# A change to a kernel

A Trainium2 kernel in raw Bass. Each change is traced through the code before it is run; then its result is given, and at the end why.

## The inputs

From the reference program:

~~~python
D_MODEL = 1024
BATCH = 1
SEQ = 512
DEPTH = 2
HEAD_DIM = 64
N_HEADS_DIL = 6
N_HEADS_DSA = 4
N_HEADS_MLA = 6
MIX_WIDTH = (N_HEADS_DIL + N_HEADS_DSA + N_HEADS_MLA) * HEAD_DIM
DILATIONS = ((128, 1), (512, 4), (2048, 16))
IDX_HEADS = 8
IDX_DIM = 64
DSA_TOPK = 256
Q_BLOCK = 128
MLA_Q_RANK = 256
MLA_KV_RANK = 128
MLA_NOPE = 64
MLA_ROPE = 32
MLA_V = 64
ROPE_THETA = 10000.0
N_BUCKETS = 32
MAX_DISTANCE = 2048
N_BIAS_HEADS = N_HEADS_DIL + N_HEADS_DSA
N_EXPERTS = 64
TOP_K = 8
EXPERT_FF = 256
SHARED_FF = 256
ROUTED_SCALE = 2.5
MOE_BLOCK = 128
DN_ALPHA = (2 * DEPTH) ** 0.25
DN_BETA = (8 * DEPTH) ** -0.25
LN_EPS = 1e-5
RMS_EPS = 1e-6
IN_SIZES = (
    N_HEADS_DIL * HEAD_DIM, N_HEADS_DIL * HEAD_DIM, N_HEADS_DIL * HEAD_DIM,
    N_HEADS_DSA * HEAD_DIM, N_HEADS_DSA * HEAD_DIM, N_HEADS_DSA * HEAD_DIM,
    IDX_HEADS * IDX_DIM, IDX_DIM, IDX_HEADS,
    MLA_Q_RANK, MLA_KV_RANK, MLA_ROPE,
)
VALUE_SEGMENTS = (2, 5)
IN_WIDTH = sum(IN_SIZES)
~~~

The reference program's inputs, by name, type and shape:

~~~text
x: float32 [1, 512, 1024]
positions: int32 [1, 512]
w_in: float32 [2, 1024, 2920]
mla_q_norm: float32 [2, 256]
mla_w_uq: float32 [2, 256, 576]
mla_kv_norm: float32 [2, 128]
mla_w_ukv: float32 [2, 128, 768]
w_out: float32 [2, 1024, 1024]
ln1_g: float32 [2, 1024]
ln1_b: float32 [2, 1024]
router_w: float32 [2, 1024, 64]
router_bias: float32 [2, 64]
exp_w1: float32 [2, 64, 1024, 256]
exp_w3: float32 [2, 64, 1024, 256]
exp_w2: float32 [2, 64, 256, 1024]
sh_w1: float32 [2, 1024, 256]
sh_w3: float32 [2, 1024, 256]
sh_w2: float32 [2, 256, 1024]
ln2_g: float32 [2, 1024]
ln2_b: float32 [2, 1024]
rel_bias: float32 [32, 10]
~~~

## The kernel

This version passes the check below. Parts that the changes do not touch are left out, as marked.

~~~python
import math
from contextlib import ExitStack
import numpy as np
import concourse.bass as bass
import concourse.mybir as mybir
from concourse.alu_op_type import AluOpType as ALU
F32 = mybir.dt.float32
I32 = mybir.dt.int32
F32R = mybir.dt.float32r
BF16 = mybir.dt.bfloat16
ACT = mybir.ActivationFunctionType
AX = mybir.AxisListType
P = 128
D, SEQ, DEPTH = 1024, 512, 2
NT = SEQ // P
KD = D // P
HD = 64
H_DIL, H_DSA, H_MLA = 6, 4, 6
# ... lines 19 to 21 left out
RQ, RKV, NOPE, ROPE = 256, 128, 64, 32
MQ = NOPE + ROPE
N_BUCKETS, MAX_DISTANCE = 32, 2048
NE, TOPK, FF, SFF = 64, 8, 256, 256
ROUTED_SCALE = 2.5
ALPHA = (2 * DEPTH) ** 0.25
# ... lines 28 to 32 left out
CAP = P
MAX_PASSES = -(-SEQ // CAP)
# ... lines 35 to 38 left out
PART = 8
# ... lines 40 to 56 left out
SPAN = P + SEQ - 1
# ... lines 58 to 96 left out
def _named(ctx, nc, names):
    return {n: ctx.enter_context(nc.semaphore(n)) for n in names.split()}
# ... lines 99 to 112 left out
def _setup(nc, d, sb):
    with ExitStack() as ctx:
        S = _named(ctx, nc, "consts_in x_in table_in positions_in bias_psum bias_row bias_row_out flip0_in flip1_in flip2_in flip3_in flip4_in mask_in bias_turned bias_out bias_stored "
                            "angle quarter sines numbers first_in")
# ... lines 117 to 128 left out
        ps = ctx.enter_context(nc.psum_tensor("ps_bias", [P, 2, 512], F32))
        ps_f = [ctx.enter_context(nc.psum_tensor(f"ps_flip{i}", [P, 512], F32)) for i in range(4)]
        half = (SPAN + 1) // 2
        x_in = d["x"].rearrange("o (t p) m -> p (o t) m", p=P)
        with nc.Block() as block:
            @block.sync
            def _(sp):
# ... lines 136 to 161 left out
            def _(pool):
                pool.sem_inc(sb["out_stored"], 16 * NT)
            @block.tensor
            def _(pe):
                pe.wait_ge(S["table_in"], 48)
                for c in range(2):
                    pe.matmul(ps[0:10, c, 0:half], raw[:], onehot[:, c * half:(c + 1) * half],
                              start=True, stop=True).then_inc(S["bias_psum"], 1)
                pe.wait_ge(S["consts_in"], 32)
                for h in range(10):
                    if h % 2 == 0:
                        pe.wait_ge(S[f"flip{h // 2}_in"], 16)
                    if h >= 4:
                        pe.wait_ge(S["bias_out"], h - 3)
                    pe.matmul(ps_f[h % 4][:], once[:, 0:P], flipped[:, h, :], start=True, stop=True
                              ).then_inc(S["bias_turned"], 1)
            @block.vector
            def _(dve):
# ... lines 180 to 186 left out
                dve.tensor_copy(sb["number"][:], once[:, P:P + CAP]).then_inc(S["numbers"], 1)
                dve.tensor_copy(sb["ones"][:], once[:, P + CAP:]).then_inc(S["numbers"], 1)
# ... lines 189 to 195 left out
                steps = 1 + NT
# ... lines 197 to 217 left out
            def _(act):
                act.wait_ge(S["quarter"], 1)
                act.activation(sb["rope"][:], ang[:], ACT.Sin).then_inc(S["sines"], 1)
                for h in range(10):
                    act.wait_ge(S["bias_turned"], h + 1)
                    act.copy(bias[:, h, :], ps_f[h % 4][:]).then_inc(S["bias_out"], 1)
# ... lines 224 to 239 left out
def _projections(nc, d, sb, l):
# ... lines 241 to 248 left out
    with ExitStack() as ctx:
        S = _named(ctx, nc, "w_in w_hi w_lo xT_lo small_in unit_made unit_out rel_used "
                            "squares mean_squares root latent_ready dve_step q_roped k_roped pool_step kr_zero rest_zero")
# ... lines 252 to 272 left out
        ps = [ctx.enter_context(nc.psum_tensor(f"pp{i}", [P, 512], F32)) for i in range(BANKS1)]
        x_sb = sb["x"]
# ... lines 275 to 281 left out
        with nc.Block() as block:
            @block.sync
            def _(sp):
                w = d["w_in"][bass.ds(l, 1)].rearrange("o (p k) c -> p (o k) c", k=KD)
                def chunk(c):
                    if c >= 2:
                        sp.wait_ge(S["w_lo"], c)
                    c0, n = CHUNKS[c]
                    sp.dma_start(wbuf[:, :, 0:n], w[:, :, c0:c0 + n]).then_inc(S["w_in"], 16)
                chunk(1)
                sp.dma_start(g_q[:], d["mla_q_norm"][bass.ds(l, 1)].rearrange("o (j p) -> p (o j)", p=P), allow_slow_non_contiguous=True).then_inc(S["small_in"], 16)
                sp.dma_start(g_kv[:], d["mla_kv_norm"][bass.ds(l, 1)].rearrange("o (j p) -> p (o j)", p=P), allow_slow_non_contiguous=True).then_inc(S["small_in"], 16)
                sp.dma_start(w_uq[:], d["mla_w_uq"][bass.ds(l, 1)].rearrange("o (j p) c -> p (o j) c", p=P)).then_inc(S["small_in"], 16)
                sp.dma_start(w_ukv[:].rearrange("p h a c -> p (h a c)"),
                             d["mla_w_ukv"][bass.ds(l, 1)].rearrange("o p c -> p (o c)")).then_inc(S["small_in"], 16)
                for c in range(2, len(CHUNKS)):
                    if c == len(CHUNKS) - 1:
                        sp.wait_ge(sb["out_stored"], (l + 1) * (16 * NT))
                    chunk(c)
            @block.tensor
            def _(pe):
                waited = set()
                for u, x in enumerate(units):
# ... lines 305 to 316 left out
                    elif kind in ("rest", "dv", "sv"):
                        t = x[-1]
                        n = CHUNKS[c][1]
                        rows = slice(t * P, (t + 1) * P)
# ... lines 321 to 328 left out
                    elif kind in ("ik", "iq", "dqk", "sqk"):
                        m = x[1] % 2 if kind != "ik" else 0
                        cols = slice(m * P, (m + 1) * P)
# ... lines 332 to 375 left out
            def halves(c):
# ... lines 377 to 383 left out
            def _(act):
# ... lines 385 to 454 left out
            def _(dve):
                steps = 0
                def step(i):
                    nonlocal steps
                    i.then_inc(S["dve_step"], 1)
                    steps += 1
                    dve.wait_ge(S["dve_step"], steps)
# ... lines 462 to 515 left out
            def _(pool):
                steps = 0
                def step(i):
                    nonlocal steps
                    i.then_inc(S["pool_step"], 1)
                    steps += 1
                    pool.wait_ge(S["pool_step"], steps)
                half = ROPE // 2
# ... lines 524 to 542 left out
def _attention(nc, d, sb, l):
    heads = ([("mla", h) for h in range(H_MLA)] + [("dil", h) for h in range(H_DIL)]
             + [("dsa", h) for h in range(H_DSA)])
    column = {"dil": 0, "dsa": H_DIL, "mla": H_DIL + H_DSA}
    units = [(kind, h, i) for kind, h in heads for i in range(NT)]
    NU = len(units)
    NS, NP, NTB = 3, 3, 2
    PADS = 4
    with ExitStack() as ctx:
        S = _named(ctx, nc, "scores_made logits_out probs_out turned probsT_out heads_made head_out "
                            "pen_added recips w_out_in bias_in pad_zero q_padded")
# ... lines 554 to 562 left out
        ps_t = [ctx.enter_context(nc.psum_tensor(f"ps_t{i}", [P, 512], F32)) for i in range(NTB)]
# ... lines 564 to 569 left out
        def q_of(kind, h, i):
            cols = slice(i * P, (i + 1) * P)
# ... lines 572 to 589 left out
        with nc.Block() as block:
            @block.sync
            def _(sp):
                sp.dma_start(bias[:], d["bias_tiles"]).then_inc(S["bias_in"], 16)
                sp.dma_start(sb["w_out"][:], d["w_out"][bass.ds(l, 1)].rearrange("o (p k) c -> p (o k) c", k=KD)
                             ).then_inc(S["w_out_in"], 16)
                sp.wait_ge(S["w_out_in"], 16)
            @block.tensor
            def _(pe):
# ... lines 599 to 633 left out
            def _(dve):
# ... lines 635 to 660 left out
            def _(act):
# ... lines 662 to 678 left out
            def _(pool):
# ... lines 680 to 704 left out
NORM_SEMS = "row_sum mean variance variance_eps deviation inverse centred"
# ... lines 706 to 711 left out
def _norm_mean(dve, S, st, t):
    dve.wait_ge(S["row_sum"], t + 1)
    dve.tensor_scalar(st[:, 1, t:t + 1], st[:, 0, t:t + 1], -1.0 / D, None, ALU.mult).then_inc(S["mean"], 1)
# ... lines 715 to 718 left out
def _norm_variance(dve, S, st, t):
    dve.wait_ge(S["variance"], t + 1)
    dve.tensor_scalar(st[:, 3, t:t + 1], st[:, 2, t:t + 1], 1.0 / D, LN_EPS, ALU.mult, ALU.add).then_inc(S["variance_eps"], 1)
def _norm_scale(dve, S, st, shift, out, t, done):
    dve.wait_ge(S["deviation"], t + 1)
    dve.reciprocal(st[:, 4, t:t + 1], st[:, 3, t:t + 1]).then_inc(S["inverse"], 1)
    dve.wait_ge(S["inverse"], t + 1)
# ... lines 726 to 735 stand in the diff
        w_out, w_out_hi, w_out_lo = sb["w_out"], sb["w_out_hi"], sb["w_out_lo"]
        r = T("r", [P, 2, D])
        junk = T("junk3", [P, D], BF16)
        st = T("st3", [P, 5, NT])
        gain, shift = T("gain1", [P, D]), T("shift1", [P, D])
        x1T = T("x1T", [P, KD, SEQ])
# ... lines 742 to 746 left out
        left, gate, place = sel, e, sel
        top8 = T("top8r", [P, NT, 8])
        gsum = T("gsum", [P, 2, NT])
        cnt = T("cnt", [P, MAX_PASSES])
        ps = lambda name, shape: ctx.enter_context(nc.psum_tensor(name, shape, F32))
# ... lines 752 to 756 left out
        ident, earlier, ones = sb["ident"][:], square[:, 0:P], square[:, P:2 * P]
        x_sb, o_sb = sb["x"], sb["o"]
        up_bank = [flat_a[:, 0:512], flat_a[:, 512:1024], ps_mix[:, 0:512], ps_mix[:, 512:1024]]
        hot, index, expert_gate = sb["hot"], sb["index"], sb["gate"]
        number, absent = sb["number"][:], sb["ones"]
        with nc.Block() as block:
            @block.sync
            def _(sp):
# ... lines 765 to 788 left out
            def _(pool):
                pool.memset(sb["rows"][:], 0.0).then_inc(S["rows_cleared"], 1)
                pool.wait_ge(S["rows_cleared"], 1)
                pool.wait_ge(S["x1_out"], 16 * NT)
                for k in range(FIRST):
                    pool.wait_ge(S["index_ready"], k + 1)
                    pool.indirect_dma_start(sb["rows"][0:CAP, k, :], None, d["x1_rows"],
                                            bass.IndirectOffsetOnAxis(ap=index[0:CAP, k, 0:1], axis=0),
                                            bounds_check=SEQ - 1, oob_is_err=False).then_inc(S[f"rows{k}_in"], 16)
                for k in range(FIRST):
                    pool.wait_ge(S[f"rows{k}_in"], 16)
            @block.tensor
            def _(pe):
# ... lines 802 to 808 left out
                def mix(t):
# ... lines 810 to 812 left out
                    for k in range(KD):
# ... lines 814 to 816 left out
                        for c in range(2):
                            out, cols = ps_mix[:, c * 512:(c + 1) * 512], slice(c * 512, (c + 1) * 512)
# ... lines 819 to 851 left out
                def pick(k):
                    pe.wait_ge(S["hot_ready"], k + 1)
                    pe.wait_ge(S["tokens"], 3)
                    if k >= 2:
                        pe.wait_ge(S["index_ready"], k - 1)
                    out = flat_x[0:CAP, (k % 2) * 512:(k % 2) * 512 + PART]
                    for t in range(NT):
                        pe.matmul(out, hot[:, k % 2, t, :], sb["parts"][:, t, k, :], start=(t == 0), stop=False)
                    pe.matmul(out, absent[:, 0:CAP], absent[:, CAP:CAP + PART], start=False, stop=True
                              ).then_inc(S["picked_made"], 1)
# ... lines 862 to 891 left out
            def _(act):
# ... lines 893 to 923 left out
            def _(dve):
                steps = 0
                def step(i):
                    nonlocal steps
                    i.then_inc(S["route_step"], 1)
                    steps += 1
                    dve.wait_ge(S["route_step"], steps)
# ... lines 931 to 993 left out
                posm = sb["posm"]
# ... lines 995 to 997 left out
                def hots(k):
                    if k >= 2:
                        dve.wait_ge(S["picked_made"], k - 1)
                    dve.tensor_tensor(hot[:, k % 2], number.unsqueeze(1).to_broadcast([P, NT, CAP]),
                                      posm[:, :, k:k + 1].to_broadcast([P, NT, CAP]), ALU.is_equal).then_inc(S["hot_ready"], 1)
                def indices(k):
                    dve.wait_ge(S["picked_made"], k + 1)
                    got = flat_x[0:CAP, (k % 2) * 512:(k % 2) * 512 + PART]
                    dve.tensor_reduce(expert_gate[0:CAP, k:k + 1], got[:, GATES:GATES + 3], AX.X, ALU.add)
                    with nc.allow_low_precision(reason="sums of two whole numbers below 2**14"):
                        dve.tensor_reduce(index[0:CAP, k, :], got[:, 0:GATES].rearrange("p (v q) -> p v q", q=2),
                                          AX.X, ALU.add).then_inc(S["index_ready"], 1)
                def gated(m):
                    dve.wait_ge(S["silu_out"], m + 1)
                    dve.wait_ge(S["up_made"], 2 * m + 2)
                    dve.tensor_tensor(act_out[:, m, :], up_bank[m + 2], act_out[:, m, :], ALU.mult).then_inc(S["gated"], 1)
# ... lines 1014 to 1017 left out
                indices(1)
                hots(3)
                gated(0)
                indices(2)
                step(dve.tensor_reduce(cnt[:, 0:1], ps_c[:, 0:NE], AX.X, ALU.max))
                step(dve.tensor_scalar(cnt[:, 1:2], cnt[:, 0:1], float(CAP), 1.0, ALU.is_gt, ALU.add))
# ... lines 1024 to 1067 stand in the diff
def _load_up(sp, d, sb, l, e, landed):
    up = _expert_weights(d)[0]
    for j in range(2):
        sp.dma_start(sb["w13"][e][:, j], up[j][bass.ds(l * NE + e, 1)].rearrange("o p k f -> p (o k) f")).then_inc(landed, 16)
def _load_down(sp, d, sb, l, e, landed):
    down = _expert_weights(d)[1]
    sp.dma_start(sb["w2"][e], down[bass.ds(l * NE + e, 1)].rearrange("o p j c -> p (o j) c")).then_inc(landed, 16)
# ... lines 1075 to 1086 stand in the diff
        w2, w2_lo = sb["w2"] + [w2_last[:]], sb["w2_lo"] + [w2_last_lo[:]]
        w13_hi = T("w13_hi", [P, 2, KD, FF], F32R)
        w2_hi = T("w2_hi", [P, 2, 2, D], F32R)
        hot, index, gate = sb["hot"], sb["index"], sb["gate"]
        rows = sb["rows"]
        chunk = sb["w_chunk"][:].rearrange("p k c -> p (k c)")
        silu = chunk[:, 0:2 * FF].rearrange("p (s c) -> p s c", s=2)
        hidden = silu
        rowsT_hi, rowsT_lo = T("rowsT_hi", [P, 2, KD, CAP], F32R), T("rowsT_lo", [P, 2, KD, CAP], F32R)
        hiddenT_hi, hiddenT_lo = T("hiddenT_hi", [P, 2, 2, CAP], F32R), T("hiddenT_lo", [P, 2, 2, CAP], F32R)
        y = [T("y", [P, D])[:], chunk[:, 2 * FF:2 * FF + D]]
        ps = lambda name, shape: ctx.enter_context(nc.psum_tensor(name, shape, F32))
        ps_up = [ps(f"ps_up{i}", [P, 2, FF]) for i in range(2)]
        ps_t, ps_y = ps("ps_t", [P, KD, P]), ps("ps_y", [P, D])
        ps_h, ps_p = ps("ps_h", [P, 4, P]), ps("ps_p", [P, 512])
        ident = sb["ident"][:]
        ident_cap = sb["ident"][0:CAP, 0:CAP]
# ... lines 1104 to 1115 stand in the diff
                        sp.dma_start(w13[x.slot][:, 0], w1[e].rearrange("o p k f -> p (o k) f")).then_inc(S[f"up{x.slot}_in"], 16)
                        sp.dma_start(w13[x.slot][:, 1], w3[e].rearrange("o p k f -> p (o k) f")).then_inc(S[f"up{x.slot}_in"], 16)
                    if x.has(-SLOTS):
# ... lines 1119 to 1133 stand in the diff
                    pool.wait_ge(S["index_ready"], x.n - FIRST + 1)
                    if x.n_at_least(SLOTS):
                        pool.wait_ge(S["rows_turned"], x.n - SLOTS + 1)
                    pool.sem_inc(S["dma_turns"], 1)
                    pool.indirect_dma_start(rows[0:CAP, x.slot, :], None, d["x1_rows"],
                                            bass.IndirectOffsetOnAxis(ap=index[0:CAP, x.step, 0:1], axis=0),
                                            bounds_check=SEQ - 1, oob_is_err=False).then_inc(S[f"rows{x.slot}_in"], 16)
                def put(x):
                    pool.wait_ge(S["y_made"], x.n + 1)
                    pool.sem_inc(S["dma_turns"], 1)
                    pool.indirect_dma_start(d["y_rows"], bass.IndirectOffsetOnAxis(ap=index[0:CAP, x.step, 1:2], axis=0),
                                            y[x.slot % 2][0:CAP, :], None, bounds_check=PLACES - 1, oob_is_err=False
                                            ).then_inc(S[f"y{x.slot % 2}_out"], 16)
# ... lines 1147 to 1160 stand in the diff
                    b = x.slot % 2
                    if x.n_at_least(FIRST + 1):
                        pe.wait_ge(S["hot_ready"], x.n - FIRST)
                        pe.wait_ge(S["index_ready"], x.n - FIRST)
                    for t in range(NT):
                        mm = pe.matmul(ps_p[0:CAP, 0:PART], hot[:, b, t, :],
                                       sb["parts"][:, t, bass.ds(x.expert, 1), :].rearrange("p o v -> p (o v)"),
                                       start=(t == 0), stop=False)
                    mm = pe.matmul(ps_p[0:CAP, 0:PART], ones[:, 0:CAP], ones[:, CAP:CAP + PART], start=False, stop=True)
                    mm.then_inc(S["picked_made"], 1)
                def turn_rows(x):
                    if x.n_at_least(FIRST):
                        pe.wait_ge(S[f"rows{x.slot}_in"], 16 * (x.times(SLOTS) - (1 if x.slot < FIRST else 0)))
# ... lines 1174 to 1177 left out
                    mm.then_inc(S["rows_turned"], 1)
                def up(x, part):
# ... lines 1180 to 1193 left out
                    mm.then_inc(S["up_made" if part else "half_made"], 1)
                def turn_hidden(x):
                    b = x.slot % 2
                    pe.wait_ge(S["hidden_ready"], x.n + 1)
                    if x.has(-1):
                        pe.wait_ge(S["hidden_lo"], x.n)
# ... lines 1200 to 1202 left out
                def down(x):
                    b = x.slot % 2
                    pe.wait_ge(S["dn_lo"], x.n + 1)
                    pe.wait_ge(S["hidden_lo"], x.n + 1)
                    if x.has(-1):
                        pe.wait_ge(S["y_made"], x.n)
                    for c in range(2):
                        for j in range(2):
                            y_out, cols = ps_y[0:CAP, c * 512:(c + 1) * 512], slice(c * 512, (c + 1) * 512)
                            hi, lo = hiddenT_hi[:, b, j, :], hiddenT_lo[:, b, j, :]
                            w_hi, w_lo = w2_hi[:, b, j, cols], w2_lo[x.slot][:, j, cols]
                            pe.matmul(y_out, hi, w_hi, start=(j == 0), stop=False)
                            pe.matmul(y_out, hi, w_lo, start=False, stop=False)
                            mm = pe.matmul(y_out, lo, w_hi, start=False, stop=(j == 1))
# ... lines 1217 to 1223 stand in the diff
                    up(x, 1)
                    if x.has(1):
# ... lines 1226 to 1243 stand in the diff
                        dve.wait_ge(S[f"y{x.slot % 2}_out"], 16 * (x + -LAP).times(2))
                    dve.tensor_reduce(gate[0:CAP, x.step:x.step + 1], ps_p[0:CAP, GATES:GATES + 3], AX.X, ALU.add)
# ... lines 1246 to 1255 stand in the diff
                    dve.tensor_tensor(hidden[0:CAP, b, :], ps_up[b][0:CAP, 1, :], silu[0:CAP, b, :], ALU.mult
                                      ).then_inc(S["hidden_ready"], 1)
                def up_lo(x, half):
                    k = slice(HALF * half, HALF * half + HALF)
                    dve.wait_ge(S["up_hi_b" if half else "up_hi_a"], x.n + 1)
                    dve.tensor_tensor(w13_lo[x.slot][:, :, k, :], w13[x.slot][:, :, k, :], w13_hi[:, :, k, :].bitcast(F32),
                                      ALU.subtract).then_inc(S["up_lo_b" if half else "up_lo_a"], 1)
# ... lines 1263 to 1266 left out
                def rows_lo(x):
                    b = x.slot % 2
                    for half, k in enumerate((slice(0, HALF), slice(HALF, KD))):
                        dve.wait_ge(S["rows_hi_b" if half else "rows_hi_a"], x.n + 1)
# ... lines 1271 to 1273 left out
                def hidden_lo(x):
                    b = x.slot % 2
                    dve.wait_ge(S["hidden_hi"], x.n + 1)
                    dve.tensor_tensor(hiddenT_lo[:, b], ps_h[:, 0:2, 0:CAP], hiddenT_hi[:, b].bitcast(F32), ALU.subtract
                                      ).then_inc(S["hidden_lo"], 1)
                up_lo(Turn(0, 0), 0)
# ... lines 1280 to 1289 stand in the diff
                        up_lo(x + 1, 0)
                    hide(x)
                    if x.has(1):
# ... lines 1293 to 1299 stand in the diff
                def up_hi(x, half):
                    k = slice(HALF * half, HALF * half + HALF)
                    if not half and x.has(-SLOTS):
                        act.wait_ge(S[f"up{x.slot}_in"], 32 * (x.times(SLOTS) - 1))
                    if x.has(-1):
                        act.wait_ge(S["up_made" if half else "half_made"], x.n)
                    act.copy(w13_hi[:, :, k, :], w13[x.slot][:, :, k, :]).then_inc(S["up_hi_b" if half else "up_hi_a"], 1)
                def dn_hi(x):
                    if x.has(-EARLY_DOWN):
                        act.wait_ge(S[f"dn{x.slot}_in"], 16 * (x.times(SLOTS) - (1 if x.slot < EARLY_DOWN else 0)))
                    if x.has(-2):
                        act.wait_ge(S["down_made"], x.n - 1)
                    act.copy(w2_hi[:, x.slot % 2], w2[x.slot]).then_inc(S["dn_hi"], 1)
                def rows_hi(x):
                    b = x.slot % 2
                    act.wait_ge(S["rows_turned"], x.n + 1)
                    if x.has(-2):
                        act.wait_ge(S["up_made"], x.n - 1)
                    act.copy(rowsT_hi[:, b, 0:HALF, :], ps_t[:, 0:HALF, 0:CAP]).then_inc(S["rows_hi_a"], 1)
                    act.copy(rowsT_hi[:, b, HALF:KD, :], ps_t[:, HALF:KD, 0:CAP]).then_inc(S["rows_hi_b"], 1)
                def hidden_hi(x):
                    act.wait_ge(S["hidden_turned"], x.n + 1)
                    if x.has(-2):
                        act.wait_ge(S["down_made"], x.n - 1)
                    act.copy(hiddenT_hi[:, x.slot % 2], ps_h[:, 0:2, 0:CAP]).then_inc(S["hidden_hi"], 1)
                def gates(x):
                    act.wait_ge(S["up_made"], x.n + 1)
                    if x.has(-2):
                        act.wait_ge(S["hidden_turned"], x.n - 1)
                    act.activation(silu[0:CAP, x.slot % 2, :], ps_up[x.slot % 2][0:CAP, 0, :], ACT.Silu).then_inc(S["silu_out"], 1)
                def scaled(x):
                    act.wait_ge(S["down_made"], x.n + 1)
                    if x.n_at_least(FIRST):
                        act.wait_ge(S["index_ready"], x.n - FIRST + 1)
                    if x.has(-2):
                        act.wait_ge(S[f"y{x.slot % 2}_out"], 16 * (x.times(2) - 1))
                    act.activation(y[x.slot % 2][0:CAP, :], ps_y[0:CAP, :], ACT.Copy, scale=gate[0:CAP, x.step:x.step + 1]
                                   ).then_inc(S["y_made"], 1)
# ... lines 1338 to 1340 left out
                def step(x):
                    if x.has(1):
                        up_hi(x + 1, 0)
                    if x.has(-1):
                        hidden_hi(x + -1)
                    gates(x)
                    if x.has(1):
                        rows_hi(x + 1)
                        up_hi(x + 1, 1)
# ... lines 1350 to 1372 stand in the diff
        with nc.Block() as block:
# ... lines 1374 to 1421 stand in the diff
                    _norm_squares(act, S, r[:, t % 2, :], st, junk, t)
# ... lines 1423 to 1432 stand in the diff
                        rest(t + 1)
                    dve.wait_ge(S["half_summed"], t + 1)
                    dve.wait_ge(S["summed"], t + 1)
                    dve.scalar_tensor_tensor(out=r[:, t % 2, :], in0=half[:, t % 2, :], scalar=1.0, in1=ps[t][:, :],
# ... lines 1437 to 1445 stand in the diff
        _restart(nc, S)
def trunk(nc, d, out):
    with ExitStack() as ctx:
        T = lambda name, shape, dt=F32: ctx.enter_context(nc.sbuf_tensor(name, shape, dt))
        d["x1_rows"] = nc.dram_tensor("x1_rows", [SEQ, D], F32).ap()
        d["y_rows"] = nc.dram_tensor("y_rows", [PLACES, D], F32).ap()
        d["bias_rows"] = nc.dram_tensor("bias_rows", [10, SPAN + 1], F32).ap()
        d["bias_tiles"] = nc.dram_tensor("bias_tiles", [P, 10, SEQ], F32).ap()
# ... lines 1454 to 1460 stand in the diff
        with nc.Fori(0, DEPTH) as l:
            with ExitStack() as kept:
                with ExitStack() as routed:
                    right = lambda name, shape, dt=F32: routed.enter_context(nc.sbuf_tensor(name, shape, dt, side="right"))
                    with ExitStack() as mixer:
                        M = lambda name, shape: mixer.enter_context(nc.sbuf_tensor(name, shape, F32))
# ... lines 1467 to 1471 left out
                        sb |= {"posm": right("posm", [P, NT, NE]), "hot": right("hot", [P, 2, NT, CAP], BF16),
                               "index": right("index", [P, LAP, 2], I32), "gate": right("gate", [P, LAP])}
                        right("region", [P, NT * D + KD * D])
                        at = nc.sbuf_top
                        view = lambda name, shape, dt, offset: nc.alloc_sbuf_tensor_at(name, shape, dt, offset=at + offset)
                        behind = NT * D * 4
                        sb |= {"o": view("o_sb", [P, NT, D], F32, 0), "w_out": view("w_out_sb", [P, KD, D], F32, behind)}
# ... lines 1479 to 1484 stand in the diff
                        sb["w2_next" + name] = view("w2_next" + name, w2_next, dt, 0)
                    w13 = _two_views(nc, routed, "w13", [P, 2, 2, KD, FF])
                    w2 = _two_views(nc, routed, "w2_first", [P, 2, D])
                    for name, up, down in zip(("", "_lo"), w13, w2):
                        sb["w13" + name] = [up[:, 0], up[:, 1], sb["w13_next" + name][:, 0], sb["w13_next" + name][:, 1]]
                        sb["w2" + name] = [down[:], sb["w2_next" + name][:, 0], sb["w2_next" + name][:, 1]]
# ... lines 1491 to 1501 stand in the diff
            def _(sp):
                sp.wait_ge(sb["out_stored"], 16 * NT * (DEPTH + 1))
_INS = ["x", "positions", "w_in", "mla_q_norm", "mla_w_uq", "mla_kv_norm", "mla_w_ukv", "w_out", "ln1_g", "ln1_b",
        "router_w", "router_bias", "exp_w1", "exp_w3", "exp_w2", "sh_w1", "sh_w3", "sh_w2", "ln2_g", "ln2_b", "rel_bias"]
# ... lines 1506 to 1516 left out
~~~

## The check

Each version is built for the chip and then run in the instruction-level simulator with its race detector on. The run must end, and the outputs must be finite and agree with the reference within bounds. A version can fail by a data race, a semaphore race, a deadlock, NaN or inf, wrong values, a read of memory that it has not written, or a refusal by the build. The simulator fills memory that was never written with NaN and refuses most reads of bytes that still belong to an earlier tile.

## Change 1, to the kernel above

~~~diff
--- before.py
+++ after.py
@@ -726,10 +726,12 @@
     dve.wait_ge(S["centred"], t + 1)
     dve.scalar_tensor_tensor(out=out, in0=out, scalar=st[:, 4, t:t + 1], in1=shift[:], op0=ALU.mult, op1=ALU.add
                              ).then_inc(done, 1)
+LAP = 8
+SLOTS = 4
 def _mix_and_route(nc, d, sb, l):
     with ExitStack() as ctx:
         S = _named(ctx, nc, NORM_SEMS + " norm_in small_in shared_in oT_made oT_out mixed mix_read x1_ready x1_out x1T_made x1T_out "
-                            "logits_made exps up_made silu_out gated out_hi out_lo oT_low rows_cleared scaled hot_ready picked_made index_ready "
+                            "logits_made exps up_made silu_out gated out_hi out_lo oT_low rows_cleared hot_ready picked_made index_ready "
                             "rows0_in rows1_in rows2_in ahead_in mask_ready pos_made route_step tables square_in tokens")
         T = lambda name, shape, dt=F32: ctx.enter_context(nc.sbuf_tensor(name, shape, dt))
         oT_hi, oT_lo = T("oT_hi", [P, 2, KD, P], F32R), sb["oT_lo"]
@@ -1024,44 +1026,37 @@
                 for q in range(2, MAX_PASSES):
                     step(dve.scalar_tensor_tensor(out=cnt[:, q:q + 1], in0=cnt[:, 0:1], scalar=float(q * CAP),
                                                   in1=cnt[:, q - 1:q], op0=ALU.is_gt, op1=ALU.add))
-                step(dve.tensor_copy(sb["passes"][:], cnt[:, MAX_PASSES - 1:MAX_PASSES]))
+                step(dve.tensor_scalar(cnt[:, 0:1], cnt[:, MAX_PASSES - 1:MAX_PASSES], float(NE // LAP), -float(NE // LAP), ALU.mult, ALU.add))
+                step(dve.tensor_copy(sb["laps_more"][:], cnt[:, 0:1]))
                 gated(1)
                 dve.wait_ge(S["gated"], 2)
-                dve.wait_ge(S["x1_out"], 16 * NT)
-                dve.wait_ge(S["x1T_made"], NT)
                 dve.wait_ge(S["hot_ready"], FIRST + 1)
-                for t in range(NT):
-                    o = dve.tensor_scalar(x_sb[:, t, :], x_sb[:, t, :], ALPHA, None, ALU.mult)
-                o.then_inc(S["scaled"], 1)
-                dve.wait_ge(S["scaled"], 1)
+                step(dve.tensor_scalar(posm[:, :, 0:FIRST + 1], posm[:, :, 0:FIRST + 1], float(CAP), None, ALU.subtract))
         _restart(nc, S)
-LAP = 8
-SLOTS = 4
 class Turn:
-    def __init__(self, lap, step):
-        self.lap, self.step = lap, step
+    def __init__(self, lap, step, final=False):
+        self.lap, self.step, self.final = lap, step, final
         self.n = lap * LAP + step
         self.slot = step % SLOTS
         self.known = isinstance(lap, int)
-        self.expert = self.n % NE if self.known else self.n
+        self.expert = self.n % NE
     def __add__(self, k):
         s = self.step + k
         return Turn(self.lap + s // LAP, s % LAP)
     def n_at_least(self, k):
         return not self.known or self.n >= k
     def has(self, k):
-        return not self.known or 0 <= self.n + k < NE
+        return self.n + k >= 0 if self.known else not self.final or self.step + k < LAP
     def times(self, slots):
         return self.lap * (LAP // slots) + self.step // slots + 1
-def _laps(eng, step):
+def _laps(eng, last, step):
     for s in range(LAP):
         step(Turn(0, s))
-    with eng.Fori(1, NE // LAP - 1) as lap:
+    with eng.Fori(1, last) as lap:
         for s in range(LAP):
             step(Turn(lap, s))
     for s in range(LAP):
-        step(Turn(NE // LAP - 1, s))
-LAST = Turn(NE // LAP - 1, LAP - 1)
+        step(Turn(last, s, final=True))
 def _expert_weights(d):
     up = [d[name].rearrange("l e (p k) f -> (l e) p k f", k=KD) for name in ("exp_w1", "exp_w3")]
     return up, d["exp_w2"].rearrange("l e (p j) c -> (l e) p j c", j=2)
@@ -1075,12 +1070,12 @@
 FIRST = 3
 EARLY_DOWN = 3
 EARLY = (2 * SLOTS + EARLY_DOWN) * 16
-def _experts(nc, d, sb, l):
+def _experts(nc, d, sb, l, last):
     with ExitStack() as ctx:
         S = _named(ctx, nc, "up0_in up1_in up2_in up3_in dn0_in dn1_in dn2_in dn3_in hot_ready picked_made index_ready "
                             "rows0_in rows1_in rows2_in rows3_in rows_turned rows_hi_a rows_hi_b rows_lo up_hi_a up_lo_a up_hi_b up_lo_b dn_hi dn_lo "
                             "half_made up_made silu_out hidden_ready hidden_turned "
-                            "hidden_hi hidden_lo down_made y_made y0_out y1_out shifted dma_turns ahead_in")
+                            "hidden_hi hidden_lo down_made shared_made y_made y0_out y1_out shifted dma_turns tail_in")
         T = lambda name, shape, dt=F32: ctx.enter_context(nc.sbuf_tensor(name, shape, dt))
         w2_last, w2_last_lo = _two_views(nc, ctx, "w2_last", [P, 2, D])
         w13, w13_lo = sb["w13"], sb["w13_lo"]
@@ -1104,12 +1099,13 @@
         number, ones = sb["number"][:], sb["ones"]
         posm = sb["posm"]
         HALF = KD // 2
+        LAST = Turn(last, LAP - 1)
         with nc.Block() as block:
             @block.sync
             def _(sp):
                 (w1, w3), w2d = _expert_weights(d)
                 def load(x):
-                    e = bass.ds(l * NE + x.n, 1)
+                    e = bass.ds(l * NE + x.expert, 1)
                     if x.has(-SLOTS):
                         sp.wait_ge(S["up_made"], x.n - SLOTS + 1)
                     if x.has(-SLOTS):
@@ -1119,15 +1115,12 @@
                         sp.wait_ge(S["down_made"], x.n - SLOTS + 1)
                     if x.has(-EARLY_DOWN):
                         sp.dma_start(w2[x.slot], w2d[e].rearrange("o p j c -> p (o j) c")).then_inc(S[f"dn{x.slot}_in"], 16)
-                _laps(sp, load)
-                sp.wait_ge(S["rows_turned"], NE)
-                for e in range(SLOTS):
-                    sp.wait_ge(S["up_made"], NE - SLOTS + e + 1)
-                    _load_up(sp, d, sb, l, e, S["ahead_in"])
-                    if e:
-                        sp.wait_ge(S["down_made"], NE - SLOTS + e)
-                        _load_down(sp, d, sb, l, e - 1, S["ahead_in"])
-                sp.wait_ge(S["ahead_in"], EARLY)
+                _laps(sp, last, load)
+                sp.wait_ge(S["rows_turned"], LAST.n + 1)
+                sp.dma_start(rows[:, 0:2], d["sh_w2"][bass.ds(l, 1)].rearrange("o (m p) c -> p (o m) c", p=P)).then_inc(S["tail_in"], 16)
+                for k, name in ((2, "ln2_g"), (3, "ln2_b")):
+                    sp.dma_start(rows[:, k, :], d[name][bass.ds(l, 1)].to_broadcast([P, D])).then_inc(S["tail_in"], 16)
+                sp.wait_ge(S["tail_in"], 48)
             @block.gpsimd
             def _(pool):
                 def gather(x):
@@ -1147,14 +1140,14 @@
                 def step(x):
                     if x.has(-2):
                         put(x + -2)
-                    gather(x + FIRST)
-                _laps(pool, step)
+                    if x.has(FIRST):
+                        gather(x + FIRST)
+                _laps(pool, last, step)
                 put(LAST + -1)
                 put(LAST)
                 for s in range(2):
-                    pool.wait_ge(S[f"y{s}_out"], 16 * (NE // 2))
-                for s in range(FIRST):
-                    pool.wait_ge(S[f"rows{s}_in"], 16 * (NE // SLOTS))
+                    pool.wait_ge(S[f"y{s}_out"], 16 * LAST.times(2))
+                    pool.sem_inc(S["dma_turns"], 1)
             @block.tensor
             def _(pe):
                 def pick(x):
@@ -1217,7 +1210,8 @@
                     mm.then_inc(S["down_made"], 1)
                 turn_rows(Turn(0, 0))
                 def step(x):
-                    pick(x + FIRST)
+                    if x.has(FIRST):
+                        pick(x + FIRST)
                     up(x, 0)
                     if x.has(-1):
                         turn_hidden(x + -1)
@@ -1226,18 +1220,36 @@
                         turn_rows(x + 1)
                     if x.has(-1):
                         down(x + -1)
-                _laps(pe, step)
+                _laps(pe, last, step)
                 turn_hidden(LAST)
                 down(LAST)
+                def shared(t, left, right):
+                    for out, cols in ((left, slice(0, 512)), (right, slice(512, 1024))):
+                        for m in range(2):
+                            mm = pe.matmul(out, sb["shared"][:, m, t * P:(t + 1) * P], rows[:, m, cols], start=(m == 0), stop=False)
+                    return mm
+                flat_t = ps_t[:].rearrange("p k c -> p (k c)")
+                pe.wait_ge(S["tail_in"], 48)
+                shared(0, *(q[:].rearrange("p a f -> p (a f)") for q in ps_up))
+                shared(1, flat_t[:, 0:512], flat_t[:, 512:1024])
+                shared(3, ps_h[:].rearrange("p k c -> p (k c)"), ps_p[:, :])
+                pe.wait_ge(S["y_made"], LAST.n + 1)
+                shared(2, ps_y[:, 0:512], ps_y[:, 512:1024]).then_inc(S["shared_made"], 1)
             @block.vector
             def _(dve):
                 def hots(x):
                     b = x.slot % 2
                     if x.n_at_least(FIRST + 2):
                         dve.wait_ge(S["picked_made"], x.n - FIRST - 1)
+                    if x.n_at_least(LAP):
+                        dve.wait_ge(S["shifted"], x.n - FIRST - 3)
                     dve.tensor_tensor(hot[:, b], number.unsqueeze(1).to_broadcast([P, NT, CAP]),
                                       posm[:, :, bass.ds(x.expert, 1)].to_broadcast([P, NT, CAP]), ALU.is_equal
                                       ).then_inc(S["hot_ready"], 1)
+                    if x.n_at_least(FIRST + 2):
+                        column = posm[:, :, bass.ds((x + -1).expert, 1)]
+                        dve.wait_ge(S["hot_ready"], x.n - FIRST - 1)
+                        dve.tensor_scalar(column, column, float(CAP), None, ALU.subtract).then_inc(S["shifted"], 1)
                 def indices(x):
                     dve.wait_ge(S["picked_made"], x.n - FIRST + 1)
                     if x.n_at_least(LAP):
@@ -1246,10 +1258,6 @@
                     with nc.allow_low_precision(reason="sums of two whole numbers below 2**14"):
                         dve.tensor_reduce(index[0:CAP, x.step, :], ps_p[0:CAP, 0:GATES].rearrange("p (v q) -> p v q", q=2),
                                           AX.X, ALU.add).then_inc(S["index_ready"], 1)
-                def next_pass():
-                    dve.wait_ge(S["hot_ready"], NE - FIRST - 1)
-                    dve.tensor_scalar(posm[:], posm[:], float(CAP), None, ALU.subtract).then_inc(S["shifted"], 1)
-                    dve.wait_ge(S["shifted"], 1)
                 def hide(x):
                     b = x.slot % 2
                     dve.wait_ge(S["silu_out"], x.n + 1)
@@ -1280,10 +1288,10 @@
                 up_lo(Turn(0, 0), 1)
                 rows_lo(Turn(0, 0))
                 def step(x):
-                    if x.known and x.n + FIRST + 1 == NE:
-                        next_pass()
-                    hots(x + (FIRST + 1))
-                    indices(x + FIRST)
+                    if x.has(FIRST + 1):
+                        hots(x + (FIRST + 1))
+                    if x.has(FIRST):
+                        indices(x + FIRST)
                     if x.has(-1):
                         hidden_lo(x + -1)
                     if x.has(1):
@@ -1293,7 +1301,7 @@
                         rows_lo(x + 1)
                         up_lo(x + 1, 1)
                     dn_lo(x)
-                _laps(dve, step)
+                _laps(dve, last, step)
                 hidden_lo(LAST)
             @block.scalar
             def _(act):
@@ -1350,23 +1358,22 @@
                     dn_hi(x)
                     if x.has(-1):
                         scaled(x + -1)
-                _laps(act, step)
+                _laps(act, last, step)
                 hidden_hi(LAST)
                 scaled(LAST)
         _restart(nc, S)
 def _second_norm(nc, d, sb, l):
     with ExitStack() as ctx:
-        S = _named(ctx, nc, NORM_SEMS + " gain2_in shift2_in shared_in first_in " + " ".join(f"y{t}a_in y{t}b_in y{t}c_in" for t in range(NT))
-                   + " paired joined half_summed summed x_ready")
+        S = _named(ctx, nc, NORM_SEMS + " first_in " + " ".join(f"y{t}a_in y{t}b_in y{t}c_in" for t in range(NT))
+                   + " half_step half_summed summed x_ready")
         QUARTER, HALF = TOPK // 4, TOPK // 2
         T = lambda name, shape: ctx.enter_context(nc.sbuf_tensor(name, shape, F32))
         got = T("got", [P, NT, TOPK, D])
-        w2 = T("sh_w2_sb", [P, 2, D])
         half = T("half_sum", [P, 2, D])
         r = T("r5", [P, 2, D])
         junk = T("junk5", [P, D])
         st = T("st5", [P, 5, NT])
-        gain, shift = T("gain2", [P, D]), T("shift2", [P, D])
+        gain, shift = sb["rows"][:, 2, :], sb["rows"][:, 3, :]
         ps = [ctx.enter_context(nc.psum_tensor(f"ps_sum{i}", [P, D], F32)) for i in range(NT)]
         ident = sb["ident"][:]
         x = sb["x"]
@@ -1374,48 +1381,25 @@
             @block.sync
             def _(sp):
                 y = d["y_rows"].rearrange("(t p s) c -> t p s c", p=P, s=TOPK)
-                sp.dma_start(w2[:], d["sh_w2"][bass.ds(l, 1)].rearrange("o (m p) c -> p (o m) c", p=P)).then_inc(S["shared_in"], 16)
                 for t in range(NT):
                     sp.dma_start(got[:, t, HALF:TOPK], y[t, :, HALF:TOPK]).then_inc(S[f"y{t}a_in"], 16)
                     sp.dma_start(got[:, t, 0:QUARTER], y[t, :, 0:QUARTER]).then_inc(S[f"y{t}b_in"], 16)
                     sp.dma_start(got[:, t, QUARTER:HALF], y[t, :, QUARTER:HALF]).then_inc(S[f"y{t}c_in"], 16)
-                    if t < 2:
-                        tile, name = ((gain, "ln2_g"), (shift, "ln2_b"))[t]
-                        sp.dma_start(tile[:], d[name][bass.ds(l, 1)].to_broadcast([P, D])).then_inc(S[("gain2_in", "shift2_in")[t]], 16)
                 _load_first_chunk(sp, d, sb, (DEPTH - 1) - l, S["first_in"])
                 for t in range(NT):
                     sp.wait_ge(S["x_ready"], t + 1)
                     sp.dma_start(d["out"][:, t * P:(t + 1) * P, :].rearrange("o p m -> p (o m)"), x[:, t, :]).then_inc(sb["out_stored"], 16)
                 sp.wait_ge(S["first_in"], 16)
-            @block.gpsimd
-            def _(pool):
-                for t in range(NT):
-                    pool.wait_ge(S[f"y{t}a_in"], 16)
-                    pool.tensor_tensor(got[:, t, TOPK - 2, :], got[:, t, TOPK - 2, :], got[:, t, TOPK - 1, :], ALU.add).then_inc(S["paired"], 1)
-                    pool.wait_ge(S["paired"], t + 1)
-                    pool.tensor_tensor(got[:, t, TOPK - 2, :], got[:, t, TOPK - 2, :], x[:, t, :], ALU.add).then_inc(S["joined"], 1)
-                    pool.wait_ge(S["joined"], t + 1)
             @block.tensor
             def _(pe):
                 halves = [slice(0, 512), slice(512, 1024)]
-                def shared(t):
-                    for cols in halves:
-                        for m in range(2):
-                            pe.matmul(ps[t][:, cols], sb["shared"][:, m, t * P:(t + 1) * P], w2[:, m, cols], start=(m == 0), stop=False)
-                def places(t):
-                    for part, slots in (("b", range(QUARTER)), ("c", range(QUARTER, HALF))):
+                for t in range(NT):
+                    for part, slots in (("a", (HALF,)), ("b", range(QUARTER)), ("c", range(QUARTER, HALF))):
                         pe.wait_ge(S[f"y{t}{part}_in"], 16)
                         for cols in halves:
                             for s in slots:
                                 mm = pe.matmul(ps[t][:, cols], ident, got[:, t, s, cols], start=False, stop=(s == HALF - 1))
                     mm.then_inc(S["summed"], 1)
-                pe.wait_ge(S["shared_in"], 16)
-                shared(0)
-                shared(1)
-                for t in range(NT):
-                    places(t)
-                    if t + 2 < NT:
-                        shared(t + 2)
             @block.scalar
             def _(act):
                 for t in range(NT):
@@ -1423,10 +1407,18 @@
                     _norm_deviation(act, S, st, t)
             @block.vector
             def _(dve):
+                steps = 0
                 def rest(t):
-                    dve.wait_ge(S["joined"], t + 1)
-                    dve.tensor_reduce(half[:, t % 2, :], got[:, t, HALF:TOPK - 1, :].rearrange("p s c -> p c s"), AX.X, ALU.add
-                                      ).then_inc(S["half_summed"], 1)
+                    nonlocal steps
+                    out = half[:, t % 2, :]
+                    dve.wait_ge(S[f"y{t}a_in"], 16)
+                    dve.tensor_tensor(out, got[:, t, HALF + 1, :], got[:, t, HALF + 2, :], ALU.add).then_inc(S["half_step"], 1)
+                    dve.wait_ge(S["half_step"], steps + 1)
+                    dve.tensor_tensor(out, out, got[:, t, HALF + 3, :], ALU.add).then_inc(S["half_step"], 1)
+                    dve.wait_ge(S["half_step"], steps + 2)
+                    steps += 2
+                    dve.scalar_tensor_tensor(out=out, in0=x[:, t, :], scalar=ALPHA, in1=out, op0=ALU.mult, op1=ALU.add
+                                             ).then_inc(S["half_summed"], 1)
                 rest(0)
                 for t in range(NT):
                     if t + 1 < NT:
@@ -1437,9 +1429,6 @@
                                              op0=ALU.mult, op1=ALU.add, accum_out=st[:, 0, t:t + 1]
                                              ).then_inc(S["row_sum"], 1)
                     _norm_mean(dve, S, st, t)
-                    if t == 0:
-                        dve.wait_ge(S["gain2_in"], 16)
-                        dve.wait_ge(S["shift2_in"], 16)
                     _norm_centre(dve, S, r[:, t % 2, :], st, gain, x[:, t, :], t)
                     _norm_variance(dve, S, st, t)
                     _norm_scale(dve, S, st, shift, x[:, t, :], t, S["x_ready"])
@@ -1454,7 +1443,7 @@
         sb = {"x": T("x_sb", [P, NT, D]),
               "mask": T("mask", [P, SEQ]), "ident": T("ident", [P, P]), "w_chunk": T("w_chunk", [P, KD, CHUNK_FIRST]),
               "row": T("row", [P, PLACE_AT + NT]), "rope": T("rope", [P, NT, 2, ROPE // 2]),
-              "number": T("number", [P, CAP], BF16), "ones": T("ones", [P, CAP + PART], BF16), "passes": T("passes", [P, 1], I32)}
+              "number": T("number", [P, CAP], BF16), "ones": T("ones", [P, CAP + PART], BF16), "laps_more": T("laps_more", [P, 1], I32)}
         sb["out_stored"] = ctx.enter_context(nc.semaphore("out_stored"))
         d["out"] = out
         _setup(nc, d, sb)
@@ -1479,6 +1468,7 @@
                         w2_next, w13_next = [P, 2, 2, D], [P, 2, 2, KD, FF]
                         _attention(nc, d, sb, l)
                     sb["shared"] = kept.enter_context(nc.sbuf_tensor("shared", [P, 2, SEQ], F32))
+                    sb["rows"] = kept.enter_context(nc.sbuf_tensor("rows", [P, SLOTS, D], F32))
                     sb["parts"] = routed.enter_context(nc.sbuf_tensor("parts", [P, NT, NE, PART], BF16))
                     for name, dt in (("", F32), ("_lo", F32R)):
                         sb["w13_next" + name] = view("w13_next" + name, w13_next, dt, behind)
@@ -1491,11 +1481,13 @@
                     sb["w_out_lo"] = view("w_out_lo", [P, KD, D], F32R, behind)
                     sb["w_out_hi"] = w13[1][:].rearrange("p s a k f -> p (s a k f)").rearrange("p (k c) -> p k c", k=KD)
                     sb["oT_lo"] = w2[1][:].rearrange("p j (k c) -> p (j k) c", c=P).rearrange("p (s k) c -> p s k c", s=2)
-                    sb["rows"] = routed.enter_context(nc.sbuf_tensor("rows", [P, SLOTS, D], F32))
                     _mix_and_route(nc, d, sb, l)
-                    passes = nc.values_load(sb["passes"][0:1, 0:1], min_val=1, max_val=MAX_PASSES)
-                    with nc.Fori(0, passes) as _:
-                        _experts(nc, d, sb, l)
+                    more = nc.values_load(sb["laps_more"][0:1, 0:1], min_val=0, max_val=(MAX_PASSES - 1) * (NE // LAP))
+                    more_laps = nc.alloc_registers("more_laps")
+                    nc.regs_alu(more_laps, more, 0, op=ALU.max)
+                    more = nc.snap(more_laps, min_val=0, max_val=(MAX_PASSES - 1) * (NE // LAP))
+                    last = nc.snap(more + (NE // LAP - 1))
+                    _experts(nc, d, sb, l, last)
                 _second_norm(nc, d, sb, l)
         with nc.Block() as block:
             @block.sync
~~~

### Trace

1. Hunks in order.
- `_mix_and_route` names: `LAP`, `SLOTS` move up; semaphore `scaled` goes.
- Route tail: `laps_more` replaces `passes`; the ALPHA scaling of `x_sb` goes; `posm` columns 0:4 are lowered by CAP.
- `Turn`/`_laps`: symbolic `last`, `final`, `expert = n % NE`.
- `_experts` sync: early reload goes; `sh_w2`, `ln2_g`, `ln2_b` go into `rows`, `tail_in` to 48.
- gpsimd: guarded gathers, end waits by `LAST.times(2)`, extra `dma_turns` increments.
- tensor: guarded `pick`; `shared(t)` into all eight PSUM banks.
- vector: per-column shift replaces `next_pass`.
- `_second_norm`: w2, gain and shift tiles go, the Pool block goes; slot 4 is summed on PE, slots 5 to 7 on DVE, ALPHA applied there.
- `trunk`: `rows` moves to `kept`; one `_experts` call with register `last`.

2. Lap count. `cnt[:, 3]` holds passes p, and the new `tensor_scalar` gives 8p - 8. Both it and the copy go through `step`, so each is waited on. p=1 gives 0, so `last` = 7 and the laps are 0, 1..6, 7: 64 turns. p=2 gives `last` = 15: 128 turns. The maximum is 24+7=31, 256 turns. The range 0..24 fits `(MAX_PASSES - 1) * (NE // LAP)`. The counts close. How the builder bounds `%` or allots registers for the symbolic final lap is not printed; this remains a build risk.

3. `Turn.has`. Lap 0: `n + k >= 0`, and forward is always true, since at least 64 turns exist. Middle: always true; n is at least 8 and the deepest look-back is 4 (SLOTS). Final: `step + k < LAP`. Pick and gather with k=3 run for steps 0..4, the last at expert turn LAST. Hots with k=4 run for steps 0..3, also ending at LAST. `x + k` loses `final`, but helpers called with it ask only negative offsets in the printed lines. `LAST` is likewise nonfinal and is passed to `put`, `turn_hidden`, `down`, `hidden_lo`, `hidden_hi` and `scaled`, whose printed questions are negative.

4. Is the shift once per use? The route makes hots 0..3, waits `hot_ready` 4 and lowers columns 0..3. Hots(4) in `_experts` skips the shift. Hots(5) waits `hot_ready` >= 1, which is hots(4), and lowers column 4. Hots(68) reads column 4; it waits `shifted` >= 62, while 63 shifts (from hots 5..67) are already issued. The wait can be met and covers shift 1. Hots(64) reads column 0, lowered in the route under `step`. Hots(8) waits 2 with 3 issued. Hots(67) reads column 3 and hots(68) lowers it. Columns touched at the same moment, x and x-1, are disjoint, also at 63/0 through the modulo. The Trainium skill on the Vector engine says its drain does not protect a same-engine read after write; the explicit waits here do.

5. Does hots overwrite a matrix still being picked? Hots(5), buffer 1, waits `picked_made` 1, which is pick(3), the previous user. This closes. Pick(4) waits `hot_ready` 1 and `index_ready` 1; both come in DVE's step 0, with indices(3) after hots(4). Pick(3) needs neither, so there is no cycle. In the final lap, step 3 gives hots(LAST) and step 4 pick, indices and gather for LAST.

6. Weights across laps. `load` takes `l * NE + x.expert`: turn 64 loads expert 0 into slot 0 after `up_made` 61, so turn 60 is finished. Down loads start at n=3; ACT at n=4 waits `dn0_in` 16*(2-1)=16. Slot 3 at n=3 waits 16*1. The route still supplies the first four up and three down weights. At turn 64 `up0_in` must be 32*(17-1)=512: loads for turns 4,8,..,64 are 16 loads of 32. It matches. The removed reload has no surviving waiter.

7. Gathers and puts. `rows0_in` for n=4 waits 16*(2-1). The surplus gathers and the Pool waits on them go together. PE's turn_rows waits for each remaining gather. End: `LAST.times(2)` = 7*4+3+1 = 32, so 512 on each y semaphore, the old `16 * (NE // 2)`. The added `dma_turns` increments have no printed waiter.

8. Tail loads into `rows`. SP waits `rows_turned` = LAST.n+1. PE turned only after each gather landed, so no gather write or PE read of `rows` is outstanding. Three DMAs give 48, and PE waits for all 48, so mixed partial completion does no harm. `sh_w2` fills slots 0,1 with shape [P,2,D]; gain and shift fill 2 and 3. Every byte is written before `_second_norm` reads it.

9. Shared matmuls against PSUM readers. Allocation sizes: `ps_up0` bank 0, `ps_up1` bank 1, `ps_t` 2-3, `ps_y` 4-5, `ps_h` 6, `ps_p` 7.
- `ps_up`: `turn_hidden(LAST)` waited `hidden_ready` LAST.n+1, which follows both silu and the multiply.
- `ps_t`: readers are `rows_hi` and `rows_lo`; the wait in `up` on `rows_lo` is in lines left out.
- `ps_h`: `down(LAST)` waits `hidden_lo` LAST.n+1, itself behind `hidden_hi`.
- `ps_p`: the last gather waited the last `index_ready`, issued after the gate reduce on DVE, and PE waited that gather.
- `ps_y`: explicit wait on `y_made` LAST.n+1.
No collision is found.

10. Do sums survive into `_second_norm`? `ps_sum0..3` are two banks each: 0-1, 2-3, 4-5, 6-7. Shared(0) wrote 0,1; shared(1) 2,3; shared(2) 4,5; shared(3) 6,7. Each t meets its own banks if allocation runs in declaration order from a freed space. `start=(m == 0)` clears each bank's bits and sets them for all 512 columns; later matmuls with `start=False` add. The Trainium skill on PSUM says bits and data belong to physical PSUM and persist, even across NEFFs. Nothing printed between the blocks writes PSUM. Whether the simulator resets bytes at a new PSUM name is not printed; the only consumers that depend on old bytes are PE accumulations, and DVE reads after PE wrote under the new name.

11. `_second_norm` sum. PE adds slot 4 after "a", 0-1 after "b", 2-3 after "c", stop at s=3. DVE adds 5+6, then 7, then ALPHA*x. All eight slots are counted once. `half_step` waits are 1,2; 3,4; 5,6; 7,8. Half buffer reuse: rest(t+1) follows iteration t-1, whose reader was waited through `row_sum`. x[t] is read before `_norm_centre(t)` overwrites it, after `half_summed` t+1. DVE has one PSUM input, `ps[t]`.

12. Unscaled x. The old scaling in the route waited on `x1_out` and `x1T_made`; with the write gone neither protects anything on DVE. Pool still waits `x1_out` before gathering. ALPHA is applied exactly once.

13. Space. `rows` is 4*4096 = 16384 bytes now live in `_second_norm`; removed there are w2 8192 + gain 4096 + shift 4096 = 16384. Neutral. In the routed scope `rows` only moves earlier; `parts`, `w13` and `w2` sit above and are freed first, so stack order holds.

14. Weighing: no ordering or arithmetic fault was found. The riskiest new access is the accumulation onto `ps_sum` banks filled as `ps_up`/`ps_t`/`ps_y`/`ps_h`/`ps_p`; matching sizes and `start=(m == 0)` in `shared` close it. Remaining doubt lies in the builder's treatment of register expressions and the simulator's treatment of PSUM under a new name. The forecast is a pass.

Verdict before the run: it passes the check (chance of passing: 72 in 100).

### Result

The version read memory that it had not written, or went out of bounds.

~~~text
RuntimeError: Attempt to read data for psum tensor ps_sum0 (id: 32) accessed memory that's potentially conflicting with
  - ps_up0 (line 1093, 
~~~

## Trying a fix

The message refuses a read through `ps_sum0` (id 32) of bytes that still belong to `ps_up0`. Its line 1093 is the `ps` lambda in `_experts`; the rest is cut. Change 1 makes `shared(0)` fill banks 0 and 1 through `ps_up`. `_second_norm` then allocates `ps_sum0` over those banks, and its first matmul, slot 4 after `y0a_in`, has `start=False`. It must read a sum that no `ps_sum0` write made. Moving `shared` out of `_second_norm` set this off. `ps_sum1` to `ps_sum3` repeat the slip over `ps_t`, `ps_y`, `ps_h` and `ps_p`. A repair can keep one owner from `shared` to the last addition. Four sums in `kept`, allocated after `_mix_and_route` frees PSUM, supply it; the experts' banks become their views. Shared matmuls moved back would undo the overlap.

~~~diff
--- before.py
+++ after.py
@@ -1091,8 +1091,8 @@
         hiddenT_hi, hiddenT_lo = T("hiddenT_hi", [P, 2, 2, CAP], F32R), T("hiddenT_lo", [P, 2, 2, CAP], F32R)
         y = [T("y", [P, D])[:], chunk[:, 2 * FF:2 * FF + D]]
-        ps = lambda name, shape: ctx.enter_context(nc.psum_tensor(name, shape, F32))
-        ps_up = [ps(f"ps_up{i}", [P, 2, FF]) for i in range(2)]
-        ps_t, ps_y = ps("ps_t", [P, KD, P]), ps("ps_y", [P, D])
-        ps_h, ps_p = ps("ps_h", [P, 4, P]), ps("ps_p", [P, 512])
+        sums = sb["sums"]
+        ps_up = [sums[0][:, i * 512:(i + 1) * 512].rearrange("p (a f) -> p a f", a=2) for i in range(2)]
+        ps_t, ps_y = sums[1][:].rearrange("p (k c) -> p k c", k=KD), sums[2]
+        ps_h, ps_p = sums[3][:, 0:512].rearrange("p (k c) -> p k c", k=4), sums[3][:, 512:1024]
         ident = sb["ident"][:]
         ident_cap = sb["ident"][0:CAP, 0:CAP]
@@ -1375,5 +1375,5 @@
         st = T("st5", [P, 5, NT])
         gain, shift = sb["rows"][:, 2, :], sb["rows"][:, 3, :]
-        ps = [ctx.enter_context(nc.psum_tensor(f"ps_sum{i}", [P, D], F32)) for i in range(NT)]
+        ps = sb["sums"]
         ident = sb["ident"][:]
         x = sb["x"]
@@ -1488,4 +1488,5 @@
                     more = nc.snap(more_laps, min_val=0, max_val=(MAX_PASSES - 1) * (NE // LAP))
                     last = nc.snap(more + (NE // LAP - 1))
+                    sb["sums"] = [kept.enter_context(nc.psum_tensor(f"ps_sum{i}", [P, D], F32)) for i in range(NT)]
                     _experts(nc, d, sb, l, last)
                 _second_norm(nc, d, sb, l)
~~~

Every shared matmul and every later addition now names the same `ps_sum` tensor, so no byte changes owner between the two functions. Four tensors of two banks fill the eight banks, and each view keeps its old shape and bank. The allocation comes after the route and ends with `kept`, so PSUM should be free on both sides. Left-out lines may use the former tensors in a way that a view refuses, and later faults in `_second_norm` may have been hidden. A pass is likely. Chance of passing: 82 in 100.

The patched version passed the check.

The run confirms that one owner per bank, from `shared` to the last addition, is enough for the check; the patched version was not run on a chip. The patch ends the refusal by carrying the same tensors across both functions. Where the `ps_sum` tensors of change 1 took the same banks, the instructions and the banks they touch stay the same, so there the patch only quiets the check and does not alter what a chip would do. It does make that match of banks certain instead of leaving it to two separate allocations. It adds no wait and gives up no part of the change. All four sums are mended, but no run tested `ps_sum1` to `ps_sum3` alone. That left-out lines accept the views was a guess, and the run bears it out.

## Why change 1 failed

The deciding rule is the check's own: it refuses most reads of bytes that still belong to an earlier tile, and a matmul that adds reads its destination. Before the change, `_second_norm` opened each bank with `start=(m == 0)` through its own `ps`, so every addition found bytes written under that same tensor.

On a chip the PSUM page of the Trainium skill says data and `has_written` bits stay with the physical bank. If all four tensors land as the shared sums did, the result is right. Harm is therefore unlikely (not run).

The trace in hindsight. Step 10 went wrong. It asked the right question, "Do sums survive into `_second_norm`?", matched the banks, and cited the persistence of physical PSUM. It then set the checker's side apart: "Whether the simulator resets bytes at a new PSUM name is not printed". No reset was needed. The check as stated refuses most reads of bytes that still belong to an earlier tile, and the step had itself noted that PE accumulations depend on old bytes.

Three printed places showed the case: the local `ps = lambda name, shape: ctx.enter_context(nc.psum_tensor(name, shape, F32))` in `_experts`, the separate `ps_sum{i}` allocation in `_second_norm`, and the removal there of the `start=(m == 0)` matmuls.

Step 14 repeated the error by letting `start=(m == 0)` in `shared` close the access. Those starts initialise tensors that are already released when `ps_sum0` is read. The bank map of steps 9 and 10 holds: the patched version keeps it and changes only which tensors own the banks.

To carry over. When a change moves the opening `start` matmul of an accumulation into an earlier scope, check that the later `start=False` matmuls use the same live PSUM allocation. Matching banks is not enough for a checker that tracks which tensor owns the bytes.
